# A change to a kernel

A Trainium2 kernel in raw Bass. Each change is traced through the code before it is run; then its result is given, and at the end why.

## The inputs

From the reference program:

~~~python
D_MODEL = 1024
BATCH = 1
SEQ = 512
DEPTH = 2
CHUNK = 64
N_EVEN = (DEPTH + 1) // 2
N_ODD = DEPTH // 2
EPS = 1e-6
NEG_INF = -1e30
A_WIDTH = 512
A_GROUPS = 8
CONV_W = 3
B_HEADS = 8
B_KV_HEADS = 2
B_HEAD_DIM = 64
WINDOW = 128
WINDOW_CHUNKS = WINDOW // CHUNK
GMLP_CHUNK = 128
C_WIDTH = 512
C_GROUPS = 8
MLA_HEADS = 8
Q_LORA = 384
KV_LORA = 256
NOPE_DIM = 64
ROPE_DIM = 32
V_DIM = 64
ROPE_THETA = 10000.0
Q_BLOCK = 128
FF_HIDDEN = -(-(8 * D_MODEL) // (3 * 256)) * 256
E_IN = 3 * A_WIDTH + (B_HEADS + 2 * B_KV_HEADS) * B_HEAD_DIM
E_MIX = A_WIDTH + B_HEADS * B_HEAD_DIM
E_SPLITS = [A_WIDTH, 2 * A_WIDTH, 3 * A_WIDTH,
            3 * A_WIDTH + B_HEADS * B_HEAD_DIM,
            3 * A_WIDTH + (B_HEADS + B_KV_HEADS) * B_HEAD_DIM]
O_IN = 2 * C_WIDTH + Q_LORA + KV_LORA + ROPE_DIM
O_MIX = C_WIDTH + MLA_HEADS * V_DIM
O_SPLITS = [C_WIDTH, 2 * C_WIDTH, 2 * C_WIDTH + Q_LORA, 2 * C_WIDTH + Q_LORA + KV_LORA]
_drawn_inputs = setup_inputs
def setup_inputs(seed: int = 0) -> dict:
    key = jax.random.key(seed)
    keys = jax.random.split(key, 24)
    counter = [0]
    def nxt():
        k = keys[counter[0]]
        counter[0] += 1
        return k
    def nrm(shape, scale):
        return scale * jax.random.normal(nxt(), shape, jnp.float32)
    def gain(shape):
        return 1.0 + 0.05 * jax.random.normal(nxt(), shape, jnp.float32)
    return {
        'x': nrm((BATCH, SEQ, D_MODEL), 1.0),
        'mix_norm': gain((DEPTH, D_MODEL)),
        'ffn_norm': gain((DEPTH, D_MODEL)),
        'w_ffn_in': nrm((DEPTH, D_MODEL, 2 * FF_HIDDEN), D_MODEL ** -0.5),
        'w_ffn_out': nrm((DEPTH, FF_HIDDEN, D_MODEL), FF_HIDDEN ** -0.5),
        'e_w_in': nrm((N_EVEN, D_MODEL, E_IN), D_MODEL ** -0.5),
        'e_conv': nrm((N_EVEN, CONV_W, A_WIDTH), CONV_W ** -0.5),
        'e_q_gain': gain((N_EVEN, B_HEAD_DIM)),
        'e_k_gain': gain((N_EVEN, B_HEAD_DIM)),
        'e_sinks': nrm((N_EVEN, B_HEADS), 1.0),
        'e_out_gain': gain((N_EVEN, E_MIX)),
        'e_w_out': nrm((N_EVEN, E_MIX, D_MODEL), E_MIX ** -0.5),
        'o_w_in': nrm((N_ODD, D_MODEL, O_IN), D_MODEL ** -0.5),
        'o_spatial': nrm((N_ODD, C_GROUPS, GMLP_CHUNK, GMLP_CHUNK), GMLP_CHUNK ** -0.5),
        'o_spatial_bias': 1.0 + nrm((N_ODD, C_GROUPS, GMLP_CHUNK), 0.1),
        'o_v_gain': gain((N_ODD, C_WIDTH)),
        'o_q_a_gain': gain((N_ODD, Q_LORA)),
        'o_kv_a_gain': gain((N_ODD, KV_LORA)),
        'o_w_uq': nrm((N_ODD, Q_LORA, MLA_HEADS * (NOPE_DIM + ROPE_DIM)), Q_LORA ** -0.5),
        'o_w_ukv': nrm((N_ODD, KV_LORA, MLA_HEADS * (NOPE_DIM + V_DIM)), KV_LORA ** -0.5),
        'o_q_gain': gain((N_ODD, NOPE_DIM + ROPE_DIM)),
        'o_k_gain': gain((N_ODD, NOPE_DIM + ROPE_DIM)),
        'o_out_gain': gain((N_ODD, O_MIX)),
        'o_w_out': nrm((N_ODD, O_MIX, D_MODEL), O_MIX ** -0.5),
    }
def setup_inputs(seed=0):
    import zlib
    import numpy as np
    out = dict(_drawn_inputs(seed))
    spreads = {}
    factors = {'o_v_gain': 4.391, 'o_q_a_gain': 3.913, 'o_q_gain': 3.8, 'o_k_gain': 4.626}
    for name, (base, spread) in spreads.items():
        noise = np.random.default_rng([zlib.crc32(name.encode()), seed]).standard_normal(out[name].shape)
        drawn = base * np.exp(spread * noise) if base else spread * noise
        out[name] = jnp.asarray(drawn.astype(out[name].dtype))
    for name, factor in factors.items():
        out[name] = (out[name] * factor).astype(out[name].dtype)
    return out
~~~

## The kernel

This version passes the check below. Parts that the changes do not touch are left out, as marked.

~~~python
from contextlib import ExitStack
import numpy as np
import concourse.bass as bass
from concourse import mybir
F32 = mybir.dt.float32
F32R = mybir.dt.float32r
BF16 = mybir.dt.bfloat16
ACT = mybir.ActivationFunctionType
ALU = mybir.AluOpType
AX = mybir.AxisListType.X
P = 128
S = 512
# ... lines 13 to 17 left out
EPS = 1e-6
HEADS = 8
# ... lines 20 to 32 left out
(M_MIX0, M_EQ, M_EK, M_EB, M_EA, M_FFN0, M_MIX1, M_CQ, M_CKV, M_KR, M_OQ, M_OK, M_OC, M_OD,
 M_FFN1) = (0, 1, 5, 6, 7, 8, 9, 10, 11, 12, 13, 21, 25, 26, 27)
TO_ROW_SCALE = (M_MIX0, M_FFN0, M_MIX1, M_FFN1)
G_FFN0, G_MIX1, G_FFN1, G_EA, G_EB, G_CONV, G_OOUT = 0, 8, 16, 24, 28, 32, 44
# ... lines 37 to 68 left out
def program(nc, x, mix_norm, ffn_norm, w_ffn_in, w_ffn_out, e_w_in, e_conv, e_q_gain, e_k_gain,
# ... lines 70 to 76 left out
    def at(name, shape, dt, offset):
        return nc.alloc_sbuf_tensor_at(name, shape, dt, offset=offset)
# ... lines 79 to 86 left out
    h_at = place[0]
    h_hi = sb("h_hi", [P, DT, S], F32R)
    h_lo = sb("h_lo", [P, DT, S], F32R)
    out_tok = at("out_tok", [P, QT, D], F32, h_at)
# ... lines 91 to 100 left out
    sinks = sb("sinks", [P, HEADS])
    eps_col = sb("eps_col", [P, 1])
# ... lines 103 to 107 left out
    row_scale = sb("row_scale", [P, S])
    acc = sb("acc", [P, S])
    temp_at = place[0]
    sq = sb("sq", [P, 2, S])
    y0 = sb("y0", [P, 2, S])
    rs = sb("rs", [P, 2, S])
    ffn_t = at("ffn_t", [P, 4, S], F32, temp_at)
    R = place[0]
    K = 1024
# ... lines 117 to 120 left out
    e_sc = at("e_sc", [P, 2, HEADS, 256], F32, R)
    yb_hi = at("yb_hi", [P, 4, S], F32R, R)
    yb_lo = at("yb_lo", [P, 4, S], F32R, R + 8 * K)
    alibi = at("alibi", [P, HEADS, 256], F32, R + 16 * K)
    e_pT = at("e_pT", [P, 4, S], F32, R + 24 * K)
    e_q = at("e_q", [P, 4, S], F32, R + 32 * K)
    e_k = at("e_k", [P, S], F32, R + 40 * K)
    e_vT = at("e_vT", [P, S], F32, R + 42 * K)
    e_v = at("e_v", [P, QT, P], F32, R + 44 * K)
    conv_h = at("conv_h", [P, 4, S], F32, R + 46 * K)
    conv_y = at("conv_y", [P, 4, S], F32, R + 54 * K)
    yb = at("yb", [P, 4, S], F32, R + 62 * K)
    ya_hi = at("ya_hi", [P, 4, S], F32R, R + 70 * K)
    ya_lo = at("ya_lo", [P, 4, S], F32R, R + 78 * K)
    gain_rows = at("gain_rows", [N_GAINS, P], F32, R + 86 * K)
    o_q = at("o_q", [P, HEADS, S], F32, R)
    yd_hi = at("yd_hi", [P, 4, S], F32R, R)
    yd_lo = at("yd_lo", [P, 4, S], F32R, R + 8 * K)
    o_k = at("o_k", [P, HEADS, S], F32, R + 16 * K)
# ... lines 140 to 146 stand in the diff
    kr = at("kr", [P, 2, S], F32, R + 52 * K)
    yc = at("yc", [P, 4, S], F32, R + 50 * K)
    o_pT = at("o_pT", [P, 2, 3, S], F32, h_at)
    k_sq = at("k_sq", [P, 2, S], F32, h_at + 12 * K)
    cq_hi = at("cq_hi", [P, 3, S], F32R, R + 56 * K)
    cq_lo = at("cq_lo", [P, 3, S], F32R, R + 62 * K)
    ckv = at("ckv", [P, 2, S], F32, R + 68 * K)
    w_spT = at("w_spT", [P, HEADS, P], F32, R + 68 * K)
    yd = at("yd", [P, 4, S], F32, R + 64 * K)
    v_c = at("v_c", [P, QT, S], F32, R + 72 * K)
    ckv_hi = at("ckv_hi", [P, 2, S], F32R, R + 80 * K)
    ckv_lo = at("ckv_lo", [P, 2, S], F32R, R + 84 * K)
    yc_hi = at("yc_hi", [P, 4, S], F32R, R + 72 * K)
    yc_lo = at("yc_lo", [P, 4, S], F32R, R + 80 * K)
    ps = ctx.enter_context(nc.psum_tensor("ps", [P, 8, S], F32))
    def sem(name):
        return ctx.enter_context(nc.semaphore(name))
# ... lines 164 to 184 left out
    h_summed = sem("h_summed")
    gains_turned = sem("gains_turned")
    gains_ready = sem("gains_ready")
    sums_ready = sem("sums_ready")
    rs_first = sem("rs_first")
    rs_square = sem("rs_square")
    rs_step = sem("rs_step")
    rs_ready = sem("rs_ready")
    rs_used = sem("rs_used")
# ... lines 194 to 263 left out
    uq_columns = sem("uq_columns")
    spatial_turned = sem("spatial_turned")
    spatial_ready = sem("spatial_ready")
    cv_ready = sem("cv_ready")
    cv_squared = sem("cv_squared")
    cv_first = sem("cv_first")
    cv_square = sem("cv_square")
    cv_step = sem("cv_step")
    cv_scale = sem("cv_scale")
    cv_normed = sem("cv_normed")
    oq_squared = sem("oq_squared")
    oq_turned = sem("oq_turned")
# ... lines 276 to 281 stand in the diff
    gates_mixed = sem("gates_mixed")
    gates_ready = sem("gates_ready")
    u_scaled = sem("u_scaled")
    u_ready = sem("u_ready")
    yc_ready = sem("yc_ready")
    yc_squared = sem("yc_squared")
    yc_summed = sem("yc_summed")
    yc_normed = sem("yc_normed")
    yc_hi_ready = sem("yc_hi_ready")
    yc_lo_ready = sem("yc_lo_ready")
    d_scores = sem("d_scores")
    d_neg_max = sem("d_neg_max")
# ... lines 294 to 298 left out
    d_pT_dve = sem("d_pT_dve")
    d_values = sem("d_values")
    d_out = sem("d_out")
    yd_squared = sem("yd_squared")
    yd_summed = sem("yd_summed")
    yd_normed = sem("yd_normed")
    yd_hi_ready = sem("yd_hi_ready")
    yd_lo_ready = sem("yd_lo_ready")
    res_turned = sem("res_turned")
    res_copied = sem("res_copied")
    out_summed = sem("out_summed")
    out_dve = sem("out_dve")
# ... lines 311 to 316 stand in the diff
        queue.dma_start(x_tok[:, :, c], x[0].rearrange("(t p) c -> p t c", p=P)[:, :, c]).then_inc(x_loaded[i], 16)
    @block.sync
    def _(sp):
        sp.dma_start(small[:, 0:256], c_small[:, 0:256]).then_inc(small_loaded, 16)
        x_quarter(sp, 0)
        def free(n):
            if n >= RAW_SLOTS:
                sp.wait_ge(lo_done, n - RAW_SLOTS + 1)
        def wide(n, w, rows, c0, cols):
            free(n)
            dst = raw[:, n % 2, 0:2 * cols].rearrange("p (k n) -> p k n", k=2)
            src = w[rows:rows + 256, c0:c0 + cols].rearrange("(k p) n -> p k n", p=P)
            sp.dma_start(dst, src).then_inc(raw_landed[n % 2], 16)
# ... lines 330 to 342 left out
        sp.dma_start(alibi[:, :, :], c_alibi.rearrange("p (h k) -> p h k", h=HEADS)).then_inc(alibi_loaded, 16)
# ... lines 344 to 397 left out
        for n in range(O_UQ[0], O_UKV):
# ... lines 399 to 403 left out
            dst = raw[:, n % 2, 0:768].rearrange("p (k n) -> p k n", k=3)
            src = o_w_uq[0].rearrange("(k p) n -> p k n", p=P)
            he, ho = 96 * 2 * j, 96 * (2 * j + 1)
            sp.dma_start(dst[:, :, 0:96], src[:, :, he:he + 96]).then_inc(raw_landed[n % 2], 16)
            sp.dma_start(dst[:, :, 128:160], src[:, :, ho + 64:ho + 96]).then_inc(raw_landed[n % 2], 16)
            sp.dma_start(dst[:, :, 192:256], src[:, :, ho:ho + 64]).then_inc(raw_landed[n % 2], 16)
# ... lines 410 to 423 left out
    def _(pool):
        rows = gain_rows
        pool.memset(eps_col[:, :], EPS)
# ... lines 427 to 431 left out
        def row(dst, src):
            pool.dma_start(dst, src).then_inc(gain_rows_loaded, 16)
# ... lines 434 to 441 left out
        row(rows[G_OOUT:G_OOUT + 8, :], o_out_gain[0].rearrange("(r c) -> r c", c=P))
# ... lines 443 to 460 left out
        pool.dma_start(sinks[:, :], e_sinks[0:1, :].broadcast_to([P, HEADS])).then_inc(sinks_loaded, 16)
# ... lines 462 to 465 left out
        for j in range(4):
            pool.wait_ge(conv_in_scaled, j + 1)
            pool.tensor_tensor(conv_h[:, j, :], conv_h[:, j, :], row_scale[:, :], ALU.mult).then_inc(conv_in_ready, 1)
        for j in range(4):
            pool.wait_ge(conv_tap_c, j + 1)
            pool.tensor_tensor(conv_y[:, j, :], conv_y[:, j, :], row_scale[:, :], ALU.mult).then_inc(conv_y_scaled, 1)
        def scale_silus(layer):
            with pool.Fori(0, NG_FF // 2) as i:
                for t in range(4):
                    pool.wait_ge(silu_done, 22 * layer + t + 1 + 4 * i)
                    pool.tensor_tensor(ffn_t[:, t, :], ffn_t[:, t, :], row_scale[:, :], ALU.mult).then_inc(silu_scaled, 1)
            for t in range(2):
                pool.wait_ge(silu_done, 22 * layer + 20 + t + 1)
                pool.tensor_tensor(ffn_t[:, t, :], ffn_t[:, t, :], row_scale[:, :], ALU.mult).then_inc(silu_scaled, 1)
# ... lines 480 to 505 left out
        for n, h in enumerate((0, 2, 4, 6, 1, 3, 5, 7)):
            a = 64 * (1 - h % 2)
            if n == 4:
                pool.wait_ge(kr_copied, 4)
            pool.tensor_copy(o_k[a:a + 64, h, :], kr[a:a + 64, 1, :]).then_inc(kr_copied, 1)
        pool.wait_ge(kr_copied, HEADS)
        uq_swap(2)
        uq_swap(3)
        for h in range(HEADS):
            m = M_OQ + h
            pool.wait_ge(rs_ready, m + 1)
            pool.tensor_tensor(o_q[:, h, :], o_q[:, h, :], rs[:, m % 2, :], ALU.mult).then_inc(rs_used, 1)
        pool.wait_ge(rs_used, used_before(M_OQ + 7))
        for p in range(4):
# ... lines 520 to 526 stand in the diff
    def g_col(i, a=0, b=P):
        return gains[a:b, i:i + 1]
    def h_gain(rnd, ft):
        return mix0_gain[:, ft:ft + 1] if rnd == 0 else g_col({1: G_FFN0, 2: G_MIX1, 3: G_FFN1}[rnd] + ft)
    V_BANKS = ((0, 1), (3, 4))
    def k_square(p):
        return (sq, k_sq)[p // 2][:, p % 2, :]
    SCORE_ORDER = (3, 2, 0, 1)
    def p_cols(i):
        c0 = P * (i * (i + 1) // 2)
        return slice(c0, c0 + P * (i + 1))
    def q_sq(h):
        return sq[:, h % 2, :] if h % 4 < 2 else sq_more[:, h % 2, :]
# ... lines 540 to 543 left out
    def _(act):
# ... lines 545 to 549 left out
        def hi(n, shift=0, count=None):
# ... lines 551 to 553 left out
            if count is None:
                act.wait_ge(raw_landed[n % 2], landed(n))
            else:
                act.wait_ge(raw_landed[n % 2], count)
# ... lines 558 to 562 left out
            for dst, src in pairs:
                ins = act.activation(dst, src, ACT.Copy)
            ins.then_inc(hi_done, 1)
        def through(p):
            while nxt[0] <= min(p + LEAD, N_LOADS - 1):
                hi(nxt[0])
                nxt[0] += 1
        def exp_table():
            act.activation(spare[:, :], eps_col[:, :], ACT.Exp)
        def rms_table():
            act.activation(spare[:, :], eps_col[:, :], ACT.Abs_reciprocal_sqrt)
        def h_high(rnd, ft):
            act.wait_ge(x_ready, 8 * rnd + ft + 1)
            act.activation(h_hi[:, ft, :], xT[:, ft, :], ACT.Copy, scale=h_gain(rnd, ft)).then_inc(h_hi_ready, 1)
        def h_square(rnd, ft):
            f = 8 * rnd + ft
            if ft >= 2:
                act.wait_ge(h_summed, f - 1)
            act.activation(sq[:, ft % 2, :], xT[:, ft, :], ACT.Square).then_inc(h_squared, 1)
        def fin(rnd, ft):
            h_high(rnd, ft)
# ... lines 584 to 597 stand in the diff
        act.wait_ge(mix0_loaded, 16)
        h_high(0, 0)
        h_high(0, 1)
        through(-4)
        h_square(0, 0)
        h_square(0, 1)
        for ft in range(2, DT):
            fin(0, ft)
            if ft % 2:
                through(-4 + ft // 2)
        through(1)
        rms(M_MIX0, ps[:, 4, :], D)
        through(3)
        for j in range(4):
            act.wait_ge(e_q_scaled, j + 1)
            act.activation(yb[:, j, :], e_q[:, j, :], ACT.Square).then_inc(e_q_squared, 1)
        through(4)
        act.wait_ge(gains_turned, 1)
        for c, scale in ((slice(0, G_OQE), 1.0), (slice(G_OQE, G_OQO + 1), O_SCALE), (slice(G_OQO + 1, N_GAINS), 1.0)):
            act.activation(gains[:, c], ps[:, 7, c], ACT.Copy, scale=scale).then_inc(gains_ready, 1)
        through(5)
        act.wait_ge(e_k_scaled, 1)
        act.activation(sq[:, 0, :], e_k[:, :], ACT.Square).then_inc(e_k_squared, 1)
# ... lines 621 to 629 left out
        def e_exp(i):
            lo, o = (128 if i == 0 else 0), 8 * (i % 2)
            if i == 0:
                exp_table()
            act.wait_ge(a_neg_max, i + 1)
            act.wait_ge(a_sink_diff, i + 1)
            for h in range(HEADS):
                act.activation(e_sc[:, i % 2, h, lo:], e_sc[:, i % 2, h, lo:], ACT.Exp,
                               bias=tiny[:, o + 1, h:h + 1],
                               accum_out=tiny[:, o + 3, h:h + 1]).then_inc(a_exp_done, 1)
            act.activation(tiny[:, o + 4, :], tiny[:, o + 2, :], ACT.Exp).then_inc(a_sink_exp, 1)
        def e_out(i):
# ... lines 642 to 647 left out
            act.activation(sq[:, i % 2, :].rearrange("p (j q) -> p j q", j=4), yb[:, :, i * P:(i + 1) * P], ACT.Square
# ... lines 649 to 662 left out
        for j in range(4):
            act.wait_ge(conv_h_ready, j + 1)
            act.activation(conv_y[:, j, :], conv_h[:, j, :], ACT.Copy, scale=g_col(G_CONV + 8 + j)).then_inc(conv_tap_a, 1)
# ... lines 666 to 673 left out
        for j0 in (0, 2):
# ... lines 675 to 677 left out
            for j in (j0, j0 + 1):
# ... lines 679 to 681 left out
                act.activation(sq[:, j % 2, :], conv_y[:, j, :], ACT.Square).then_inc(ya_squared, 1)
# ... lines 683 to 695 left out
        def ffn(layer, bank0):
# ... lines 697 to 701 left out
            def group(t0, dst, shift):
# ... lines 703 to 706 left out
                for t in range(2):
                    act.wait_ge(hidden_ready, 1 + c + t0 + t + 1 + shift)
                    act.activation(dst[:, t, :], ffn_t[:, (t0 + t) % 4, :], ACT.Copy).then_inc(hidden_hi, 1)
# ... lines 710 to 727 left out
        for ft in range(4):
            fin(2, ft)
        through(FFN_OUT[0] + 21)
        for ft in range(4, 8):
# ... lines 732 to 735 left out
        act.activation(tiny[:, 0, 0:4], ps[:, 5, 0:4], ACT.Abs_reciprocal_sqrt, bias=eps_col[:, :], scale=1.0 / D
                       ).then_inc(tok_first, 1)
        act.wait_ge(tok_first, 1)
        act.activation(tiny[:, 5, 0:4], tiny[:, 0, 0:4], ACT.Square, scale=float((0.5 / D) ** 0.5)
                       ).then_inc(tok_square, 1)
        through(O_CQ + 3)
        for j in range(3):
# ... lines 743 to 745 left out
            act.activation(sq[:, j % 2, :], cq[:, j, :], ACT.Square).then_inc(cq_squared, 1)
# ... lines 747 to 752 left out
        for j in range(2):
            act.wait_ge(ckv_scaled, j + 1)
            act.activation(sq[:, j, :], ckv[:, j, :], ACT.Square).then_inc(ckv_squared, 1)
        act.wait_ge(ckv_scaled, 3)
        act.wait_ge(ckv_summed, 2)
        act.activation(sq[:, 0, :], kr[:, 0, :], ACT.Square).then_inc(ckv_squared, 1)
# ... lines 759 to 773 left out
        for t in range(QT):
            act.activation(v_c[:, t, :], ps[:, t, :], ACT.Gelu_apprx_tanh, scale=tiny[:, 6, t:t + 1]).then_inc(cv_ready, 1)
        def q_squares(j, b0):
            act.wait_ge(load_used, O_UQ[j] + 1)
            for i in range(2):
                h = 2 * j + i
                if h >= 4:
                    act.wait_ge(sums_ready, M_OQ + h - 3)
                elif h >= 2:
                    act.wait_ge(spatial_turned, 2)
                act.activation(q_sq(h), ps[:, b0 + i, :], ACT.Square).then_inc(oq_squared, 1)
# ... lines 785 to 794 left out
        for t in range(QT):
# ... lines 796 to 798 left out
            act.activation(kr[:, 0, :], v_c[:, t, :], ACT.Square, accum_out=tiny[:, 7, t:t + 1]).then_inc(cv_squared, 1)
        act.wait_ge(cv_squared, QT)
        act.activation(tiny[:, 8, 0:4], tiny[:, 7, 0:4], ACT.Abs_reciprocal_sqrt, bias=eps_col[:, :], scale=1.0 / 512
                       ).then_inc(cv_first, 1)
        act.wait_ge(cv_first, 1)
        act.activation(tiny[:, 13, 0:4], tiny[:, 8, 0:4], ACT.Square, scale=float((0.5 / 512) ** 0.5)
# ... lines 805 to 814 left out
            act.wait_ge(u_scaled, j + 1)
            act.activation(u_c[:, j, :], u_c[:, j, :], ACT.Gelu_apprx_tanh).then_inc(u_ready, 1)
        def key_squares(half):
            act.wait_ge(keys_done, half + 1)
            act.wait_ge(sums_ready, M_OK)
            for j in range(2):
                act.activation(k_square(2 * half + j), ps[:, 4 + 2 * half + j, :], ACT.Square).then_inc(ok_squared, 1)
        def value_copy(half):
            act.wait_ge(load_used, O_UKV + half + 1)
            act.activation(o_v[:, 0:2, 256 * half:256 * half + 256],
                           ps[:, V_BANKS[half][0], :].rearrange("p (t c) -> p t c", t=2), ACT.Copy).then_inc(ov_act, 1)
        key_squares(0)
# ... lines 827 to 839 stand in the diff
                act.wait_ge(sums_ready, M_OK + 4)
            else:
                act.wait_ge(yc_summed, j - 1)
# ... lines 843 to 850 stand in the diff
            for n, i in enumerate(SCORE_ORDER):
                if n:
                    act.wait_ge(d_neg_max, QT * h + (1, 3, 3, 4)[n])
                act.activation(o_p[:, h % 2, p_cols(i)], score(i), ACT.Exp,
                               bias=tiny[:, o + 1, i:i + 1],
                               accum_out=tiny[:, o + 2, i:i + 1]).then_inc(d_exp_done, 1)
        def o_out(j):
            act.wait_ge(d_values, j + 1)
            act.activation(yd[:, j, :], ps[:, 7, :], ACT.Copy).then_inc(d_out, 1)
# ... lines 860 to 867 stand in the diff
                o_exp(h + 1)
            if h and h % 2 == 0:
                o_out(h // 2 - 1)
            act.wait_ge(d_probs_turned, h + 1)
            if h >= 2:
# ... lines 873 to 883 stand in the diff
            if h == 6:
                rms_table()
                through(112)
        through(113)
        o_out(3)
        through(O_OUT)
        rms(M_OD, ps[:, 7, :], 512)
        for j in range(4):
            act.wait_ge(yd_normed, j + 1)
            act.activation(yd_hi[:, j, :], yd[:, j, :], ACT.Copy).then_inc(yd_hi_ready, 1)
        residual(3, O_OUT)
        ffn(1, 0)
# ... lines 896 to 902 left out
    def _(dve):
        TT, STT, TS, TC = dve.tensor_tensor, dve.scalar_tensor_tensor, dve.tensor_scalar, dve.tensor_copy
        nxt = [0]
        def lo(n, shift=0):
# ... lines 907 to 910 left out
            for dst, src, high in parts:
                ins = TT(dst, src, high, ALU.subtract)
            ins.then_inc(lo_done, 1)
        def through(p):
            while nxt[0] <= min(p + LEAD, N_LOADS - 1):
                lo(nxt[0])
                nxt[0] += 1
        def low(dst, src, high, done):
            TT(dst, src, high.bitcast(F32), ALU.subtract).then_inc(done, 1)
        def fin(rnd, ft):
            h_low(rnd, ft)
            h_sum(rnd, ft)
        def h_low(rnd, ft):
            f = 8 * rnd + ft
            dve.wait_ge(h_hi_ready, f + 1)
            STT(out=h_lo[:, ft, :], in0=xT[:, ft, :], scalar=h_gain(rnd, ft), in1=h_hi[:, ft, :].bitcast(F32),
# ... lines 927 to 960 stand in the diff
                for j in two:
                    STT(out=tiles[:, j, :], in0=tiles[:, j, :], scalar=g_col(gain0 + j), in1=r,
                        op0=ALU.mult, op1=ALU.mult).then_inc(done, 1)
                for j in two:
                    dve.wait_ge(high_done, j + 1)
                    low(low_[:, j, :], tiles[:, j, :], high[:, j, :], low_done)
                if j0 == 0 and between:
                    between()
            dve.sem_inc(rs_used, 1)
        dve.sem_inc(hidden_ready, 1)
        dve.wait_ge(small_loaded, 16)
        def x_copy(ft):
            dve.wait_ge(x_turned, ft + 1)
            TC(xT[:, ft, :], ps[:, ft, :]).then_inc(x_ready, 1)
        for ft in range(4):
# ... lines 976 to 982 left out
        for ft in range(2, DT):
# ... lines 984 to 992 left out
        for j in range(4):
            TT(e_q[:, j, :], ps[:, j, :], row_scale[:, :], ALU.mult).then_inc(e_q_scaled, 1)
        through(5)
        dve.wait_ge(load_used, E_KV + 2)
        TT(e_k[:, :], ps[:, 4, :], row_scale[:, :], ALU.mult).then_inc(e_k_scaled, 1)
        TT(e_vT[:, :], ps[:, 5, :], row_scale[:, :], ALU.mult).then_inc(e_v_scaled, 1)
        def e_norm(m, bank, tile, gain):
            r = rms(m, ps[:, bank, :], 1)
            STT(out=tile, in0=tile, scalar=g_col(gain), in1=r, op0=ALU.mult, op1=ALU.mult).then_inc(rs_used, 1)
# ... lines 1002 to 1011 left out
        def e_max(i):
# ... lines 1013 to 1023 left out
            TT(tiny[:, o, :], tiny[:, o, :], sinks[:, :], ALU.max).then_inc(a_max, 1)
            dve.wait_ge(a_max, i + 1)
            TS(tiny[:, o + 1, :], tiny[:, o, :], -1.0, None, ALU.mult).then_inc(a_neg_max, 1)
            TT(tiny[:, o + 2, :], sinks[:, :], tiny[:, o, :], ALU.subtract).then_inc(a_sink_diff, 1)
        def scale_and_bias(dst, scores, penalty):
            STT(out=dst, in0=scores, scalar=E_SCALE, in1=penalty, op0=ALU.mult, op1=ALU.add).then_inc(a_biased, 1)
        def e_prob(i):
            lo_, o = (128 if i == 0 else 0), 8 * (i % 2)
            dve.wait_ge(a_sink_exp, i + 1)
            TT(tiny[:, o + 5, :], tiny[:, o + 3, :], tiny[:, o + 4, :], ALU.add).then_inc(a_denominator, 1)
# ... lines 1034 to 1036 left out
            for h in range(HEADS):
                TS(e_sc[:, i % 2, h, lo_:], e_sc[:, i % 2, h, lo_:], tiny[:, o + 6, h:h + 1], None, ALU.mult
                   ).then_inc(a_probs, 1)
        def e_pt(i):
            dve.wait_ge(a_probs_turned, i + 1)
            dve.wait_ge(a_values, i)
            for b in range(4):
                TC(e_pT[:, b, :], ps[:, 4 + b, :]).then_inc(a_pT_dve, 1)
        def e_sum(i):
            dve.wait_ge(yb_squared, i + 1)
            dve.tensor_reduce(acc[:, i * P:(i + 1) * P], sq[:, i % 2, :].rearrange("p (j q) -> p q j", j=4), AX, ALU.add
# ... lines 1048 to 1051 left out
        for j in range(4):
            TT(conv_h[:, j, :], ps[:, j, :], row_scale[:, :], ALU.mult).then_inc(conv_in_scaled, 1)
# ... lines 1054 to 1059 left out
        dve.wait_ge(sums_ready, M_MIX0 + 1)
# ... lines 1061 to 1066 left out
        for j in range(4):
            dve.wait_ge(conv_in_ready, j + 1)
            TT(conv_h[:, j, :], ps[:, j, :], conv_h[:, j, :], ALU.mult).then_inc(conv_h_ready, 1)
# ... lines 1070 to 1072 left out
        for j in range(4):
            dve.wait_ge(conv_tap_a, j + 1)
            STT(out=conv_y[:, j, 1:], in0=conv_h[:, j, 0:S - 1], scalar=g_col(G_CONV + 4 + j), in1=conv_y[:, j, 1:],
                op0=ALU.mult, op1=ALU.add).then_inc(conv_tap_b, 1)
# ... lines 1077 to 1079 left out
        for j in range(4):
            dve.wait_ge(conv_tap_b, j + 1)
            STT(out=conv_y[:, j, 2:], in0=conv_h[:, j, 0:S - 2], scalar=g_col(G_CONV + j), in1=conv_y[:, j, 2:],
                op0=ALU.mult, op1=ALU.add).then_inc(conv_tap_c, 1)
# ... lines 1084 to 1089 left out
        def ya_tiles():
            dve.wait_ge(load_used, E_AB + 4)
            for j in range(4):
                dve.wait_ge(conv_y_scaled, j + 1)
                TT(conv_y[:, j, :], ps[:, j, :], conv_y[:, j, :], ALU.mult).then_inc(ya_ready, 1)
# ... lines 1095 to 1100 left out
        def add_x(rnd, last_load, ft0, bank0):
            dve.wait_ge(load_used, last_load + 1)
            for j in range(4):
                TT(xT[:, ft0 + j, :], ps[:, bank0 + j, :], xT[:, ft0 + j, :], ALU.add).then_inc(x_ready, 1)
# ... lines 1105 to 1113 left out
        def ffn(layer, bank0):
# ... lines 1115 to 1119 left out
            def group(t0, b0, load, dst_hi, dst_lo, shift, load_shift):
                dve.wait_ge(load_used, load + 4 + load_shift)
                for t in range(2):
                    TT(ffn_t[:, (t0 + t) % 4, :], ps[:, b0 + t, :], row_scale[:, :], ALU.mult).then_inc(gate_scaled, 1)
                for t in range(2):
                    b = (t0 + t) % 4
                    dve.wait_ge(silu_scaled, c + t0 + t + 1 + shift)
                    TT(ffn_t[:, b, :], ps[:, b0 + 2 + t, :], ffn_t[:, b, :], ALU.mult).then_inc(hidden_ready, 1)
                for t in range(2):
                    dve.wait_ge(hidden_hi, c + t0 + t + 1 + shift)
                    TT(dst_lo[:, t, :], ffn_t[:, (t0 + t) % 4, :], dst_hi[:, t, :].bitcast(F32), ALU.subtract
# ... lines 1131 to 1155 left out
        STT(out=tiny[:, 5, 0:4], in0=ps[:, 5, 0:4], scalar=D * EPS, in1=tiny[:, 5, 0:4], op0=ALU.add, op1=ALU.mult
            ).then_inc(tok_step, 1)
        dve.wait_ge(tok_step, 1)
        STT(out=tiny[:, 6, 0:4], in0=tiny[:, 5, 0:4], scalar=1.5, in1=tiny[:, 0, 0:4], op0=ALU.subtract, op1=ALU.mult,
            reverse0=True).then_inc(tok_scale, 1)
        through(O_CQ + 3)
        dve.wait_ge(load_used, O_CQ + 4)
        for j in range(3):
            TT(cq[:, j, :], ps[:, j, :], row_scale[:, :], ALU.mult).then_inc(cq_scaled, 1)
# ... lines 1165 to 1170 left out
        for j in range(2):
            TT(ckv[:, j, :], ps[:, 4 + j, :], row_scale[:, :], ALU.mult).then_inc(ckv_scaled, 1)
        TT(kr[:, 0, :], ps[:, 6, :], row_scale[:, :], ALU.mult).then_inc(ckv_scaled, 1)
# ... lines 1174 to 1179 left out
        STT(out=kr[:, 0, :], in0=kr[:, 0, :], scalar=g_col(G_KR), in1=r, op0=ALU.mult, op1=ALU.mult).then_inc(kr_normed, 1)
        dve.wait_ge(kr_normed, 1)
        dve.sem_inc(rs_used, 1)
        TT(kr[:, 0, :], kr[:, 0, :], tables[:, TAB_KEY:TAB_KEY + S], ALU.mult).then_inc(kr_terms, 1)
        through(O_CV + 2)
        dve.wait_ge(kr_added, 1)
        TC(kr[:, 1, :], ps[:, 5, :]).then_inc(kr_rotated, 1)
        through(O_CV + 3)
        def q_tiles(j, b0):
            for i in range(2):
# ... lines 1190 to 1192 left out
                STT(out=o_q[:, h, :], in0=ps[:, b0 + i, :], scalar=g_col(G_OQO if h % 2 else G_OQE),
# ... lines 1194 to 1207 left out
        TS(tiny[:, 7, 0:4], tiny[:, 7, 0:4], 512 * EPS, None, ALU.add).then_inc(cv_step, 1)
        dve.wait_ge(cv_step, 1)
        TT(tiny[:, 13, 0:4], tiny[:, 7, 0:4], tiny[:, 13, 0:4], ALU.mult).then_inc(cv_step, 1)
        dve.wait_ge(cv_step, 2)
        STT(out=tiny[:, 15, 0:4], in0=tiny[:, 13, 0:4], scalar=1.5, in1=tiny[:, 8, 0:4], op0=ALU.subtract, op1=ALU.mult,
            reverse0=True).then_inc(cv_scale, 1)
# ... lines 1214 to 1216 left out
        through(109)
        q_norm(2, 4)
        through(110)
        q_norm(3, 6)
        dve.wait_ge(load_used, O_CU[3] + 1)
        for j in range(4):
            TT(u_c[:, j, :], ps[:, j, :], row_scale[:, :], ALU.mult).then_inc(u_scaled, 1)
        def key_gains(half):
            for j in range(2):
                dve.wait_ge(ok_squared, 2 * half + j + 1)
                TS(k_pairs[half][:, j, :], ps[:, 4 + 2 * half + j, :], g_col(G_OK), None, ALU.mult).then_inc(ok_gained, 1)
        def value_copy(half):
# ... lines 1229 to 1236 stand in the diff
        key_gains(1)
        through(111)
        dve.wait_ge(gate_bias_loaded, 32)
        dve.wait_ge(gates_mixed, 1)
        dve.wait_ge(kr_copied, HEADS)
        for j in range(4):
# ... lines 1243 to 1253 stand in the diff
                dve.wait_ge(d_scores, QT * h + (1, 3, 3, 4)[n])
                dve.tensor_reduce(tiny[:, o + 1, i:i + 1], score(i), AX, ALU.max, negate=True).then_inc(d_neg_max, 1)
        def o_prob(h):
            o = 8 * (h % 2)
            dve.wait_ge(d_exp_done, QT * (h + 1))
            dve.reciprocal(tiny[:, o + 3, 0:4], tiny[:, o + 2, 0:4]).then_inc(d_inverse, 1)
            dve.wait_ge(d_inverse, h + 1)
            for i in range(QT):
                p = o_p[:, h % 2, p_cols(i)]
# ... lines 1263 to 1322 stand in the diff
        r = rms(M_OD, ps[:, 7, :], 512)
        normed(yd, G_OOUT + 4, r, 4, yd_normed, yd_hi, yd_lo, yd_hi_ready, yd_lo_ready)
        residual(3, O_OUT, 0)
        ffn(1, 0)
        through(FFN_OUT[1] + 9)
        dve.wait_ge(res_copied, 4)
        dve.wait_ge(load_used, FFN_OUT[1] + 11)
        for t in range(QT):
            TT(out_tok[:, t, 0:512], ps[:, 4 + t, :], out_tok[:, t, 0:512], ALU.add).then_inc(out_dve, 1)
        through(N_LOADS - 1)
        dve.wait_ge(res_copied, 8)
        for t in range(QT):
            dve.wait_ge(out_summed, t + 1)
            TT(out_tok[:, t, 512:1024], ps[:, t, :], out_tok[:, t, 512:1024], ALU.add).then_inc(out_dve, 1)
    @block.tensor
    def _(pe):
        MM = pe.matmul
        def product(dst, st_hi, st_lo, mv_hi, mv_lo, start, stop):
            MM(dst, st_hi, mv_hi, start=start, stop=False)
            MM(dst, st_hi, mv_lo, start=False, stop=False)
            return MM(dst, st_lo, mv_hi, start=False, stop=stop)
# ... lines 1344 to 1359 left out
        def plain(cols, count):
            return lambda w, kk: [w[:, cols * kk + P * t:cols * kk + P * t + P] for t in range(count)]
        H = lambda k: (h_hi[:, k, :], h_lo[:, k, :])
        def mean(m, bank, weights, src):
            MM(ps[:, bank, :], weights, src, start=True, stop=True).then_inc(sums_ready, 1)
        pe.wait_ge(small_loaded, 16)
        for ft in range(DT):
# ... lines 1367 to 1371 left out
        def e_load(n, j, count, tiles, b0, per=2, extra=None):
            if n < E_Q + 4:
                pe.wait_ge(h_lo_ready, per * (j + 1))
            load(n, tiles, range(per * j, per * j + per), H, range(b0, b0 + count), j == 0, j == DT // per - 1, extra=extra)
        pe.wait_ge(x_ready, 4)
        for j in range(4):
            e_load(E_Q + j, j, 4, plain(512, 4), 0)
            if j == 2:
                pe.wait_ge(h_summed, 8)
                pe.wait_ge(x_ready, 8)
                mean(M_MIX0, 4, ones, acc[:, :])
        pe.wait_ge(rs_step, M_MIX0 + 1)
# ... lines 1384 to 1396 left out
        pe.wait_ge(rs_step, M_EQ + 1)
        mean(M_EQ + 2, 6, mean64, yb[:, 2, :])
        pe.wait_ge(rs_step, M_EQ + 2)
# ... lines 1400 to 1403 left out
        mean(M_EK, 4, mean64, sq[:, 0, :])
# ... lines 1405 to 1420 left out
        def e_turn(i):
            pe.wait_ge(a_probs, HEADS * (i + 1))
# ... lines 1423 to 1444 left out
        pe.wait_ge(rs_used, 5)
# ... lines 1446 to 1468 left out
        mean(M_EB, 5, ones, acc[:, :])
# ... lines 1470 to 1479 left out
        def ea_mean(j, part):
            if (j, part) == (1, 1):
                pe.wait_ge(ya_ready, 4)
                pe.wait_ge(ya_summed, 4)
                mean(M_EA, 3, ones, acc[:, :])
        def ea_read(kk, t):
            if (kk, t) == (0, 3):
                pe.wait_ge(rs_step, M_EA + 1)
        pe.wait_ge(rs_step, M_EB + 1)
# ... lines 1489 to 1492 left out
        def ffn_in(layer, bank0):
# ... lines 1494 to 1499 left out
            for j in range(4):
# ... lines 1501 to 1503 left out
                if j == 1:
                    pe.wait_ge(x_ready, 8 * rnd + 8)
                    pe.wait_ge(h_summed, 8 * rnd + 8)
                    mean(M_FFN0 if layer == 0 else M_FFN1, (1 - bank0) * 4, ones, acc[:, :])
            pe.wait_ge(rs_step, (M_FFN0 if layer == 0 else M_FFN1) + 1)
# ... lines 1509 to 1544 left out
        for j in range(4):
            pe.wait_ge(h_lo_ready, 16 + 2 * j + 2)
            load(O_CQ + j, plain(384, 3), (2 * j, 2 * j + 1), H, range(3), j == 0, j == 3)
            if j == 2:
                pe.wait_ge(x_ready, 24)
                pe.wait_ge(h_summed, 24)
                mean(M_MIX1, 4, ones, acc[:, :])
                for t in range(QT):
                    ins = MM(ps[:, 5, t:t + 1], acc[:, t * P:(t + 1) * P], ones[:, 0:1], start=True, stop=True)
                ins.then_inc(tok_sums, 1)
        pe.wait_ge(rs_step, M_MIX1 + 1)
        pe.wait_ge(tok_step, 1)
        def cq_mean():
            pe.wait_ge(cq_summed, 3)
            mean(M_CQ, 3, ones, acc[:, :])
# ... lines 1560 to 1562 left out
        pe.wait_ge(rs_step, M_CQ + 1)
        pe.wait_ge(cq_scaled, 3)
        for j in range(4):
            n = O_CV + j
            ready(n)
            for kk in range(2):
                if (j, kk) == (1, 1):
                    pe.wait_ge(ckv_scaled, 3)
                    pe.wait_ge(ckv_summed, 2)
                    mean(M_CKV, 4, ones, acc[:, :])
                    pe.wait_ge(ckv_squared, 3)
                    mean(M_KR, 5, ones, sq[:, 0, :])
# ... lines 1575 to 1599 left out
        pe.wait_ge(rs_step, M_KR + 1)
# ... lines 1601 to 1608 left out
        pe.wait_ge(rs_step, M_OQ + 2)
        q_load(2, 4)
        pe.wait_ge(rs_step, M_OQ + 4)
# ... lines 1612 to 1615 left out
        def key_tiles(half):
            n = O_UKV + half
            ready(n)
            pe.wait_ge(rs_step, M_OQ + 6 + 2 * half)
# ... lines 1620 to 1625 left out
        def value_tiles(half):
# ... lines 1627 to 1630 left out
            else:
                pe.wait_ge(gates_ready, 4)
                pe.wait_ge(rs_step, M_OK + 1)
# ... lines 1634 to 1651 left out
        for p in range(4):
            pe.wait_ge(ok_gained, p + 1)
            mean(M_OK + p, 4 + p, mean64, k_square(p))
        value_tiles(0)
        value_tiles(1)
        def o_scores(h):
            for n, i in enumerate(SCORE_ORDER):
# ... lines 1659 to 1661 left out
                MM(s_, o_q[:, h, i * P:(i + 1) * P], o_k[:, h, 0:P * (i + 1)], start=True, stop=False)
# ... lines 1663 to 1689 left out
        pe.wait_ge(kr_copied, HEADS)
        pe.wait_ge(columns_set, 1)
        pe.wait_ge(ok_normed, 1)
        o_scores(0)
        pe.wait_ge(rs_used, used_before(M_OK))
        o_scores(1)
        pe.wait_ge(rs_step, M_OK + 3)
        pe.wait_ge(ov_act, 2)
        pe.wait_ge(ov_dve, 2)
        for h in range(HEADS - 1):
            if 0 < h:
                if h % 2 == 0:
                    pe.wait_ge(rs_used, used_before(M_OK + h // 2))
                else:
# ... lines 1704 to 1712 stand in the diff
        def od_tail(j, part):
            if (j, part) == (0, 0):
                o_turn(7)
            if (j, part) == (0, 1):
                o_values(3)
            if (j, part) == (1, 1):
                pe.wait_ge(yd_summed, 4)
                mean(M_OD, 7, ones, acc[:, :])
        def od_read(kk, t):
            if (kk, t) == (0, 3):
                pe.wait_ge(rs_step, M_OD + 1)
        pe.wait_ge(rs_step, M_OC + 1)
        pe.wait_ge(d_exp_done, QT * HEADS)
        out_loads(O_OUT, 0, (yc_hi, yc_lo), yc_lo_ready, True, od_tail)
        out_loads(O_OUT + 2, 4, (yc_hi, yc_lo), yc_lo_ready, True, before=od_read)
# ... lines 1728 to 1770 left out
def constants():
# ... lines 1772 to 1793 left out
    slopes = 2.0 ** -np.arange(1, HEADS + 1)
    alibi = np.where(seen[:, None, :], -slopes[None, :, None] * np.abs(q - k)[:, None, :], NEG)
    return small.astype(f), tables.astype(f), alibi.reshape(P, HEADS * 256).astype(f)
# ... lines 1797 to 1813 left out
~~~

## The check

Each version is built for the chip and then run in the instruction-level simulator with its race detector on. The run must end, and the outputs must be finite and agree with the reference within bounds. A version can fail by a data race, a semaphore race, a deadlock, NaN or inf, wrong values, a read of memory that it has not written, or a refusal by the build. The simulator fills memory that was never written with NaN and refuses most reads of bytes that still belong to an earlier tile.

## Change 1, to the kernel above

~~~diff
--- before.py
+++ after.py
@@ -140,7 +140,9 @@
     o_v = at("o_v", [P, QT, S], F32, R + 32 * K)
     o_p = at("o_p", [P, 2, 1280], F32, R + 40 * K)
     cq = at("cq", [P, 3, S], F32, R + 40 * K)
-    k_pairs = (at("k_pair_a", [P, 2, S], F32, R + 45 * K), at("k_pair_b", [P, 2, S], F32, h_at + 16 * K))
+    k_pairs = (at("k_pair_a", [P, 2, S], F32, h_at + 28 * K), at("k_pair_b", [P, 2, S], F32, h_at + 16 * K))
+    y0_k = at("y0_k", [P, 2, S], F32, h_at + 20 * K)
+    rs_k = at("rs_k", [P, 2, S], F32, h_at + 24 * K)
     sq_more = at("sq_more", [P, 2, S], F32, R + 48 * K)
     u_c = at("u_c", [P, 4, S], F32, R + 60 * K)
     w_sp = at("w_sp", [P, HEADS, P], F32, R + 48 * K)
@@ -276,6 +278,7 @@
     keys_done = sem("keys_done")
     ok_squared = sem("ok_squared")
     ok_gained = sem("ok_gained")
+    oc_log = sem("oc_log")
     ok_normed = sem("ok_normed")
     ov_act = sem("ov_act")
     ov_dve = sem("ov_dve")
@@ -311,6 +314,10 @@
     out_stored = sem("out_stored")
     def used_before(m):
         return sum(1 for i in range(m + 1) if i not in TO_ROW_SCALE)
+    def y0_of(m):
+        return y0_k[:, m - M_OK - 2, :] if m in (M_OK + 2, M_OK + 3) else y0[:, m % 2, :]
+    def rs_of(m):
+        return rs_k[:, m - M_OK - 2, :] if m in (M_OK + 2, M_OK + 3) else rs[:, m % 2, :]
     block = ctx.enter_context(nc.Block())
     def x_quarter(queue, i):
         c = slice(256 * i, 256 * i + 256)
@@ -520,7 +527,7 @@
             m = M_OK + p
             pool.wait_ge(rs_ready, m + 1)
             pool.wait_ge(ok_normed, p + 1)
-            pool.tensor_tensor(o_k[64:128, 2 * p + 1, :], k_pairs[p // 2][64:128, p % 2, :], rs[64:128, m % 2, :], ALU.mult
+            pool.tensor_tensor(o_k[64:128, 2 * p + 1, :], k_pairs[p // 2][64:128, p % 2, :], rs_of(m)[64:128, :], ALU.mult
                                ).then_inc(rs_used, 1)
         pool.wait_ge(rs_used, used_before(M_OK + 3))
         scale_silus(1)
@@ -584,14 +591,15 @@
             h_square(rnd, ft)
         def rms(m, src, n):
             act.wait_ge(sums_ready, m + 1)
-            if m >= 2:
+            own = m in (M_OK + 2, M_OK + 3)
+            if m >= 2 and not own:
                 act.wait_ge(rs_ready, m - 1)
-            act.activation(y0[:, m % 2, :], src, ACT.Abs_reciprocal_sqrt, bias=eps_col[:, :], scale=1.0 / n
+            act.activation(y0_of(m), src, ACT.Abs_reciprocal_sqrt, bias=eps_col[:, :], scale=1.0 / n
                            ).then_inc(rs_first, 1)
-            if m >= 2 and used_before(m - 2):
+            if m >= 2 and used_before(m - 2) and not own:
                 act.wait_ge(rs_used, used_before(m - 2))
             act.wait_ge(rs_first, m + 1)
-            act.activation(rs[:, m % 2, :], y0[:, m % 2, :], ACT.Square, scale=float((0.5 / n) ** 0.5)
+            act.activation(rs_of(m), y0_of(m), ACT.Square, scale=float((0.5 / n) ** 0.5)
                            ).then_inc(rs_square, 1)
         act.wait_ge(columns_set, 1)
         rms_table()
@@ -827,13 +835,10 @@
         key_squares(1)
         rms_table()
         through(111)
-        rms(M_OK, ps[:, 4, :], 1)
-        rms(M_OK + 1, ps[:, 5, :], 1)
+        for p in range(4):
+            rms(M_OK + p, ps[:, 4 + p, :], 1)
+        exp_table()
         value_copy(0)
-        rms(M_OK + 2, ps[:, 6, :], 1)
-        rms(M_OK + 3, ps[:, 7, :], 1)
-        exp_table()
-        value_copy(1)
         def yc_square(j):
             act.wait_ge(yc_ready, j + 1)
             if j < 2:
@@ -843,8 +848,6 @@
             act.activation(sq[:, j % 2, :], yc[:, j, :], ACT.Square).then_inc(yc_squared, 1)
         def o_exp(h):
             o = 8 * (h % 2)
-            if h == 1:
-                act.wait_ge(rs_used, used_before(M_OK + 1))
             if h >= 2:
                 act.wait_ge(d_probs_turned, h - 1)
             act.wait_ge(d_neg_max, QT * h + 1)
@@ -860,8 +863,11 @@
             act.wait_ge(d_out, j + 1)
             if j >= 2:
                 act.wait_ge(yd_summed, j - 1)
+            elif j == 1:
+                act.wait_ge(yc_summed, 4)
             act.activation(sq[:, j % 2, :], yd[:, j, :], ACT.Square).then_inc(yd_squared, 1)
         o_exp(0)
+        value_copy(1)
         o_exp(1)
         for h in range(HEADS):
             if 1 <= h < HEADS - 1:
@@ -873,11 +879,16 @@
                 act.wait_ge(d_values, h // 2)
             act.activation(o_pT[:, h % 2, 0, :], ps[:, 4, :], ACT.Copy).then_inc(d_pT_act, 1)
             act.activation(o_pT[:, h % 2, 2, 0:256], ps[:, 6, 0:256], ACT.Copy).then_inc(d_pT_act, 1)
-            if h < 2:
-                yc_square(2 * h)
-                yc_square(2 * h + 1)
-            if h == 2:
-                rms(M_OC, ps[:, 3, :], 512)
+            for j in ((0, 1), (2,), (3,))[h] if h < 3 else ():
+                yc_square(j)
+            if h == 3:
+                act.wait_ge(sums_ready, M_OC + 1)
+                act.wait_ge(rs_used, used_before(M_OK + 1))
+                act.activation(rs_of(M_OC), ps[:, 3, :], ACT.Ln, bias=eps_col[:, :], scale=1.0 / 512).then_inc(oc_log, 1)
+                act.wait_ge(oc_log, 1)
+                act.activation(y0_of(M_OC), rs_of(M_OC), ACT.Exp, scale=-0.5).then_inc(rs_first, 1)
+                act.wait_ge(rs_first, M_OC + 1)
+                act.activation(rs_of(M_OC), y0_of(M_OC), ACT.Square, scale=float((0.5 / 512) ** 0.5)).then_inc(rs_square, 1)
             if 3 <= h < 7:
                 act.wait_ge(yc_normed, h - 2)
                 act.activation(yc_hi[:, h - 3, :], yc[:, h - 3, :], ACT.Copy).then_inc(yc_hi_ready, 1)
@@ -927,34 +938,38 @@
                 op0=ALU.mult, op1=ALU.subtract).then_inc(h_lo_ready, 1)
         def h_sum(rnd, ft):
             f = 8 * rnd + ft
+            if ft == 0:
+                return
             dve.wait_ge(h_squared, f + 1)
-            if ft == 0:
+            if ft == 1:
                 if rnd:
                     dve.wait_ge(sums_ready, (M_MIX0, M_EA, M_FFN0, M_OD)[rnd] + 1)
-                TC(acc[:, :], sq[:, 0, :]).then_inc(h_summed, 1)
+                TT(acc[:, :], sq[:, 0, :], sq[:, 1, :], ALU.add).then_inc(h_summed, 2)
             else:
                 dve.wait_ge(h_summed, f)
                 TT(acc[:, :], acc[:, :], sq[:, ft % 2, :], ALU.add).then_inc(h_summed, 1)
         def sum_squares(squared, summed, count, read_by):
-            for j in range(count):
+            for j in range(1, count):
                 dve.wait_ge(squared, j + 1)
-                if j == 0:
+                if j == 1:
                     dve.wait_ge(sums_ready, read_by + 1)
-                    TC(acc[:, :], sq[:, 0, :]).then_inc(summed, 1)
+                    TT(acc[:, :], sq[:, 0, :], sq[:, 1, :], ALU.add).then_inc(summed, 2)
                 else:
                     dve.wait_ge(summed, j)
                     TT(acc[:, :], acc[:, :], sq[:, j % 2, :], ALU.add).then_inc(summed, 1)
         def rms(m, src, n):
-            b = m % 2
+            rms_step(m, src, n)
+            return rms_end(m)
+        def rms_step(m, src, n):
             dve.wait_ge(rs_square, m + 1)
-            STT(out=rs[:, b, :], in0=src, scalar=n * EPS, in1=rs[:, b, :], op0=ALU.add, op1=ALU.mult
-                ).then_inc(rs_step, 1)
+            STT(out=rs_of(m), in0=src, scalar=n * EPS, in1=rs_of(m), op0=ALU.add, op1=ALU.mult).then_inc(rs_step, 1)
+        def rms_end(m):
             dve.wait_ge(rs_step, m + 1)
-            dst = row_scale[:, :] if m in TO_ROW_SCALE else rs[:, b, :]
-            STT(out=dst, in0=rs[:, b, :], scalar=1.5, in1=y0[:, b, :], op0=ALU.subtract, op1=ALU.mult, reverse0=True
+            dst = row_scale[:, :] if m in TO_ROW_SCALE else rs_of(m)
+            STT(out=dst, in0=rs_of(m), scalar=1.5, in1=y0_of(m), op0=ALU.subtract, op1=ALU.mult, reverse0=True
                 ).then_inc(rs_ready, 1)
             dve.wait_ge(rs_ready, m + 1)
-            return rs[:, b, :]
+            return rs_of(m)
         def normed(tiles, gain0, r, count, done, high, low_, high_done, low_done, between=None):
             for j0 in range(0, count, 2):
                 two = range(j0, min(j0 + 2, count))
@@ -1229,8 +1244,10 @@
             dve.wait_ge(load_used, O_UKV + half + 1)
             TC(o_v[:, 2:4, 256 * half:256 * half + 256], ps[:, V_BANKS[half][1], :].rearrange("p (t c) -> p t c", t=2)
                ).then_inc(ov_dve, 1)
+        def k_step(p):
+            rms_step(M_OK + p, ps[:, 4 + p, :], 1)
         def k_norm(p):
-            r = rms(M_OK + p, ps[:, 4 + p, :], 1)
+            r = rms_end(M_OK + p)
             dve.wait_ge(ok_gained, p + 1)
             TT(o_k[0:64, 2 * p, :], k_pairs[p // 2][0:64, p % 2, :], r[0:64, :], ALU.mult).then_inc(ok_normed, 1)
         key_gains(0)
@@ -1243,11 +1260,12 @@
             STT(out=yc[:, j, :].rearrange("p (n i) -> p n i", n=QT), in0=ps[:, j, :].rearrange("p (n i) -> p n i", n=QT),
                 scalar=g_col(G_V + j), in1=gate_bias[:, j:j + 1, :].broadcast_to([P, QT, P]),
                 op0=ALU.mult, op1=ALU.add).then_inc(gates_ready, 1)
+        k_step(0)
         k_norm(0)
+        k_step(1)
+        value_copy(0)
         k_norm(1)
-        value_copy(0)
-        k_norm(2)
-        value_copy(1)
+        k_step(2)
         def o_max(h):
             o = 8 * (h % 2)
             for n, i in enumerate(SCORE_ORDER):
@@ -1263,60 +1281,85 @@
                 TS(p, p, tiny[:, o + 3, i:i + 1], None, ALU.mult).then_inc(d_probs, 1)
         def yd_sum(j):
             dve.wait_ge(yd_squared, j + 1)
-            if j:
+            if j == 1:
+                dve.wait_ge(sums_ready, M_OC + 1)
+                TT(acc[:, :], sq[:, 0, :], sq[:, 1, :], ALU.add).then_inc(yd_summed, 2)
+            else:
                 dve.wait_ge(yd_summed, j)
                 TT(acc[:, :], acc[:, :], sq[:, j % 2, :], ALU.add).then_inc(yd_summed, 1)
-            else:
-                dve.wait_ge(sums_ready, M_OC + 1)
-                TC(acc[:, :], sq[:, 0, :]).then_inc(yd_summed, 1)
         def yc_gate(j):
             dve.wait_ge(gates_ready, j + 1)
             dve.wait_ge(u_ready, j + 1)
             TT(yc[:, j, :], yc[:, j, :], u_c[:, j, :], ALU.mult).then_inc(yc_ready, 1)
         def yc_sum(j):
             dve.wait_ge(yc_squared, j + 1)
-            if j == 0:
+            if j == 1:
                 dve.wait_ge(sums_ready, M_CKV + 1)
-                TC(acc[:, :], sq[:, 0, :]).then_inc(yc_summed, 1)
+                TT(acc[:, :], sq[:, 0, :], sq[:, 1, :], ALU.add).then_inc(yc_summed, 2)
             else:
                 dve.wait_ge(yc_summed, j)
                 TT(acc[:, :], acc[:, :], sq[:, j % 2, :], ALU.add).then_inc(yc_summed, 1)
-        o_max(0)
-        yc_gate(0)
-        yc_gate(1)
-        o_prob(0)
-        o_max(1)
-        yc_gate(2)
-        yc_gate(3)
-        k_norm(3)
-        for h in range(HEADS):
-            if h:
-                o_prob(h)
-            if 1 <= h < HEADS - 1:
-                o_max(h + 1)
+        def o_pt(h):
             dve.wait_ge(d_probs_turned, h + 1)
             if h >= 2:
                 dve.wait_ge(d_values, h // 2)
             TC(o_pT[:, h % 2, 1, :], ps[:, 5, :]).then_inc(d_pT_dve, 1)
-            if h < 2:
-                yc_sum(2 * h)
-                yc_sum(2 * h + 1)
-            if h == 3:
-                dve.wait_ge(rs_used, used_before(M_OK + 3))
-                r_c = rms(M_OC, ps[:, 3, :], 512)
-            if 3 <= h < 7:
-                STT(out=yc[:, h - 3, :], in0=yc[:, h - 3, :], scalar=g_col(G_OOUT + h - 3), in1=r_c,
-                    op0=ALU.mult, op1=ALU.mult).then_inc(yc_normed, 1)
-            if 4 <= h:
-                dve.wait_ge(yc_hi_ready, h - 3)
-                low(yc_lo[:, h - 4, :], yc[:, h - 4, :], yc_hi[:, h - 4, :], yc_lo_ready)
-            if h >= 3 and h % 2:
-                yd_sum(h // 2 - 1)
-            if h == 6:
-                through(112)
-            if h == 7:
-                dve.wait_ge(yc_normed, 4)
-                dve.sem_inc(rs_used, 1)
+        def yc_norm(j):
+            STT(out=yc[:, j, :], in0=yc[:, j, :], scalar=g_col(G_OOUT + j), in1=rs_of(M_OC),
+                op0=ALU.mult, op1=ALU.mult).then_inc(yc_normed, 1)
+        def yc_low(j):
+            dve.wait_ge(yc_hi_ready, j + 1)
+            low(yc_lo[:, j, :], yc[:, j, :], yc_hi[:, j, :], yc_lo_ready)
+        o_max(0)
+        yc_gate(0)
+        value_copy(1)
+        yc_gate(1)
+        o_prob(0)
+        o_max(1)
+        k_norm(2)
+        o_pt(0)
+        o_prob(1)
+        o_max(2)
+        yc_gate(2)
+        o_pt(1)
+        k_step(3)
+        yc_sum(1)
+        o_prob(2)
+        o_max(3)
+        yc_gate(3)
+        k_norm(3)
+        yc_sum(2)
+        o_pt(2)
+        yc_sum(3)
+        o_prob(3)
+        o_max(4)
+        o_pt(3)
+        rms_step(M_OC, ps[:, 3, :], 512)
+        rms_end(M_OC)
+        yc_norm(0)
+        o_prob(4)
+        o_max(5)
+        o_pt(4)
+        yc_norm(1)
+        yc_low(0)
+        o_prob(5)
+        o_max(6)
+        o_pt(5)
+        yc_norm(2)
+        yc_low(1)
+        yd_sum(1)
+        o_prob(6)
+        o_max(7)
+        o_prob(7)
+        o_pt(6)
+        yc_norm(3)
+        dve.wait_ge(yc_normed, 4)
+        dve.sem_inc(rs_used, 1)
+        yc_low(2)
+        yc_low(3)
+        o_pt(7)
+        yd_sum(2)
+        through(112)
         through(113)
         yd_sum(3)
         through(O_OUT)
@@ -1704,9 +1747,10 @@
                     pe.wait_ge(ok_normed, (h + 1) // 2 + 1)
                 o_scores(h + 1)
             if h == 2:
+                pe.wait_ge(rs_step, M_OK + 4)
+            if h == 3:
                 pe.wait_ge(yc_summed, 4)
                 mean(M_OC, 3, ones, acc[:, :])
-                pe.wait_ge(rs_step, M_OK + 4)
             if h and h % 2 == 0:
                 o_values(h // 2 - 1)
             o_turn(h)
~~~

### Trace

1. The hunks, in order.
 - SBUF: `k_pair_a` goes to `h_at + 28 * K`; `y0_k` and `rs_k` appear at h_at+20K and +24K.
 - New semaphore `oc_log`; helpers `y0_of`, `rs_of`; the Pool key product reads `rs_of(m)`.
 - ACT `rms`: the M_OK+2 and M_OK+3 cases use their own buffers and skip two waits.
 - ACT keys: four `rms` in a row, then `exp_table`; `value_copy(1)` moves behind `o_exp(0)`.
 - `o_exp`: the `rs_used` wait at h == 1 is removed.
 - `o_out`: for j == 1 a wait on `yc_summed` 4 is added.
 - ACT head loop: `yc_square` is spread over h = 0, 0, 1, 2; M_OC is formed by Ln and Exp at h == 3.
 - DVE: the first two squares are summed by one add with increment 2; `rms` is split into step and end; the head loop is written out.
 - PE: `wait yc_summed 4` and the M_OC mean move from h == 2 to h == 3; the `rs_step` wait stays at h == 2.

2. Space at h_at. `h_hi` is 8·512·4 = 16K, `h_lo` another 16K up to h_at+32K. `o_pT` takes 0–12K, `k_sq` 12–16K, `k_pair_b` 16–20K, `y0_k` 20–24K, `rs_k` 24–28K, `k_pair_a` 28–32K. No overlap, and no growth. Could PE still be reading `h_lo`? DVE waits `load_used, O_CU[3] + 1` before `u_scaled` and thus before `key_gains`; ACT writes `y0_k` after `sums_ready` of the key means, which PE issues after those loads. The Trainium skill's TensorE page says matmuls complete in program order. Closed.

3. The removed wait in `o_exp(1)`. `o_p` spans R+40K to R+50K; its second half starts at 45K, where `k_pair_a` used to lie. The pair has moved away. `sq_more` (48–52K) is read by the M_OQ means, and `key_squares` already waited `sums_ready, M_OK`. Closed.

4. ACT `rms` for M_OK = 21 to 24. m = 22 waits `rs_ready` 21, so norms 0–20 only; m = 23 and 24 use fresh buffers, each written by Abs_reciprocal_sqrt, then `rs_first` m+1, then Square. DVE `rms_step` waits `rs_square` m+1, `rms_end` waits `rs_step` m+1, Pool waits `rs_ready` m+1. Every read follows its own write. Closed.

5. Key banks. `k_step(0..2)` release banks 4–6 before PE's `rs_step, M_OK + 3`, ahead of `o_turn(0)`. Bank 7 is released by `k_step(3)`, for which PE waits `rs_step, M_OK + 4` at h == 2 before `o_values(0)`. Closed as far as printed; the body of `o_values` is left out.

6. Is there a cycle up to h = 2? DVE runs `o_max(0)`, gates, `o_prob(0)`, `o_max(1)`, `k_norm(2)`, `o_pt(0)`; PE turns head 0 after `rs_step` M_OK+3 (already done) and both value copies (DVE's second follows `yc_gate(0)`, ACT's follows `o_exp(0)`). Then come `o_prob(1)`, `o_max(2)` (PE h = 1 needs `ok_normed` 2, done), `yc_gate(2)`, `o_pt(1)`, `k_step(3)`, `yc_sum(1)` (ACT squared 0 and 1 at h = 0). `o_max(3)` needs PE's `o_scores(3)`, behind `rs_used` of M_OK+1, which Pool gives after `k_norm(1)`. No cycle on the printed lines.

7. Sums by one add. `yc_sum(1)` raises `yc_summed` by 2; `yc_square(2)` waits 1, `yc_square(3)` waits 2, both after the add that read `sq[0]` and `sq[1]`. `yc_sum(2)` gives 3, `yc_sum(3)` gives 4. The h rounds: `h_square(ft)` waits `f - 1`, met by the 2. The same form holds for `yd_summed`. Counts agree. The ACT waits of the ya and cq squares are left out.

8. `sq` between yc and yd. Uses of `sq[:, 0, :]`: `yc_square(2)` writes it at ACT h = 1; DVE `yc_sum(2)` reads it; then `o_out(0)` writes `ACT.Square` of `yd[0]` into it at ACT h = 2. Does anything hold that write behind the read? `o_out(0)` waits `d_values` 1 and `d_out` 1. The new `elif j == 1` covers only `sq[1]`; the j = 0 case has no wait on `yc_summed`.

9. Following `d_values` 1 back. PE at h == 2: `rs_used` of M_OK+1, `o_scores(3)`, `rs_step` M_OK+4, `o_values(0)`. Before the change `pe.wait_ge(yc_summed, 4)` stood ahead of `o_values(0)` in that iteration, so `d_values` 1 implied all yc sums. That wait now comes at h == 3. What remains is `k_step(3)` and `o_pt(1)`, both ahead of `yc_sum(1)` on DVE, so before `yc_sum(2)`.

10. ACT's other waits before `o_out(0)`: `o_exp(3)` waits `d_probs_turned` 2 and `d_neg_max` up to 16, from `o_max(3)`. DVE order is `yc_sum(1)`, `o_prob(2)`, `o_max(3)`, `yc_gate(3)`, `k_norm(3)`, `yc_sum(2)`, `o_pt(2)`. The last of those known to ACT is `o_max(3)`. The wait `d_probs_turned` 3 and `yc_square(3)` come after `o_out(0)` in the loop body. Could an unseen wait inside `o_values(0)` close it? Nothing DVE signals between `o_max(3)` and `o_pt(2)` belongs to the values product, and `o_pt(2)` needs `o_turn(2)`, which PE issues later. Only an explicit `yc_summed` wait would do, and the printed one was moved. So ACT's write and DVE's read of `sq[:, 0, :]` are unordered: if ACT is first, `yc_sum(2)` adds a yd square.

11. Remaining places. `yd[0]` and `yd[1]` lie over `u_c[2]` and `u_c[3]` (R+64K–68K): `yc_square(2)` has waited `yc_ready` 3 before `o_out(0)`, and `yc_square(3)` 4 before `o_out(1)`. Closed. M_OC = 25 uses `rs[1]` and `y0[1]`, last used by M_OK = 21; `rs_used` of M_OK+1 covers it. Ln with scale 1/512, then Exp with −0.5, gives the inverse root; legal on ScalarE. `yd_sum(1)` waits `sums_ready` M_OC+1 before overwriting `acc`. All close.

12. Weighing: one fault, met at ACT h = 2 on every schedule as a missing order, though the bytes may still come out right. No earlier deadlock or unwritten read was found. The forecast is a data race on `sq[:, 0, :]` between the square in `o_out(0)` and `yc_sum(2)`.

Verdict before the run: it fails with a data race (chance of passing: 8 in 100).

### Result

The version failed with a data race.

~~~text
RaceCondition: Single-core race (core 0)
WRITE(sq_69) without proper synchronization with prior op READ(sq_69) which is DVE instruction #541, but this WRITE is only synchronized with DVE instructions through #537.
Prior Instruction I-2910 : DVE TensorTensor wait:S[yc_summed]>=2 out=[dt.float32@acc_68_set:[[512, 128], [1, 512]]] in=[dt.float32@acc_68_set:[[512, 128], [1, 512]], dt.float32@sq_69_set:[[1024, 128], [1, 512]]] op=AluOpType.add  update:S[yc_summed]++1
Current Instruction I-1571 : ACT Activation wait:S[d_out]>=1 out=[dt.float32@sq_69_set:[[1024, 128], [1, 512]]] in=[dt.float32@yd_113_set:[[2048, 128], [1, 512]], 0, 1, 0] func=ActivationFunctionType.Square  update:S[yd_squared]++1
~~~

## Trying a fix

Steps 8 to 10 found it. ACT I-1571 is the square in `o_out(0)`, waiting `d_out` 1; DVE I-2910 is `yc_sum(2)`, #541. The #537 ACT knows is the last reduction of `o_max(3)`; #538 to #540 are `yc_gate(3)` and `k_norm(3)`. The write needs `yc_summed` 3.

~~~diff
--- before.py
+++ after.py
@@ -864,6 +864,6 @@
             if j >= 2:
                 act.wait_ge(yd_summed, j - 1)
-            elif j == 1:
-                act.wait_ge(yc_summed, 4)
+            else:
+                act.wait_ge(yc_summed, 3 + j)
             act.activation(sq[:, j % 2, :], yd[:, j, :], ACT.Square).then_inc(yd_squared, 1)
         o_exp(0)
~~~

`yc_summed` reaches 3 only with `yc_sum(2)`, so the write of `sq[:, 0, :]` follows its read; j = 1 keeps 4. No cycle arises: `yc_sum(2)` needs `yc_square(2)` from h = 1 and stands before `o_pt(2)`. The increment to 4 waits for count 3, so it cannot race the new wait. The remaining risk is a second fault among left-out waits, or in the late head loop, where `o_pt(7)` now precedes `through(112)`. Chance of passing: 88 in 100.

The patched version passed the check.

The patched version passed, so the race is gone and no second fault showed in the simulator; it was not run on a chip. The patch cures the fault. What it gives up is an overlap: ACT at h = 2 now waits for `yc_sum(2)` before the square of `yd[0]` and before its copies of head 2's turned probabilities. The wait for j = 1 is unchanged. No other printed place needs mending.

## Why change 1 failed

The rule is that a write into a reused buffer must be ordered after every read of the old contents. Before the change PE waited `yc_summed` 4 at h == 2, ahead of `o_values(0)`, so `d_values` 1 carried all four sums to ACT.

A chip is exposed too (not run): the Trainium skill's overview says engines run in parallel and synchronize only through semaphores, so the yd square could enter the yc sum.

The trace in hindsight. Steps 8 to 10 decided it, and they hold: the pair is that of the message, and the moved wait is in the diff. Recounted: `yc_summed` 2, 3, 4; `d_neg_max` 16 after `o_max(3)`; the h_at layout ends at 32K. The result settles step 10's doubt about the left-out body of `o_values`: it holds no wait that orders the pair. Steps 5 and 6 also rested on left-out PE bodies, and step 7 left the ya and cq waits open. The patched version differs only in the wait, so its pass supports all three in the simulator.

To carry over. When a wait on one engine is moved later, list the buffer reuses on other engines that it ordered through a chain of semaphores, and check each index of the reused buffer, not only the one given a new wait.
